# A change to a kernel

A Trainium2 kernel in Tile for eight cores. Each change is traced through the code before it is run; then its result is given, and at the end why.

## The reference

~~~python
import jax, jax.numpy as jnp
from jax import lax
import numpy as np
D_MODEL = 1024
BATCH = 1
SEQ = 2048
DEPTH = 1
GRID_W = 64
Q_BLOCK = 128
ROPE_THETA = 10000.0
EPS = 1e-6
D_MIX = D_MODEL
A_HEAD_DIM = 64
A_WIDTH = D_MIX // 2
A_HEADS = A_WIDTH // A_HEAD_DIM
A_KV_HEADS = 2
B_WIDTH = D_MIX - A_WIDTH
B_V_HEAD_DIM = 128
B_HEADS = B_WIDTH // B_V_HEAD_DIM
B_NOPE_DIM = 64
B_ROPE_DIM = 32
B_QK_DIM = B_NOPE_DIM + B_ROPE_DIM
B_Q_RANK = 384
B_KV_RANK = 256
_SIZES = (
    A_WIDTH,
    A_KV_HEADS * A_HEAD_DIM,
    A_KV_HEADS * A_HEAD_DIM,
    A_WIDTH,
    B_Q_RANK,
    B_KV_RANK,
    B_ROPE_DIM,
    B_WIDTH,
)
N_IN = int(sum(_SIZES))
_SPLITS = tuple(int(v) for v in np.cumsum(_SIZES)[:-1])
kernel_name = "hybrid_gqa_mla_parallel_groups"
def rms_norm(x, g):
    xf = x.astype(jnp.float32)
    y = xf * lax.rsqrt(jnp.mean(xf * xf, axis=-1, keepdims=True) + EPS)
    return (y * g.astype(jnp.float32)).astype(x.dtype)
def axial_rope_tables(seq_len, dim):
    rows = seq_len // GRID_W
    row = jnp.repeat(jnp.arange(rows, dtype=jnp.float32), GRID_W)
    col = jnp.tile(jnp.arange(GRID_W, dtype=jnp.float32), rows)
    half = dim // 2
    inv = 1.0 / (ROPE_THETA ** (jnp.arange(0, half, 2, dtype=jnp.float32) / half))
    ang_r = row[:, None] * inv[None, :]
    ang_c = col[:, None] * inv[None, :]
    return jnp.cos(ang_r), jnp.sin(ang_r), jnp.cos(ang_c), jnp.sin(ang_c)
def _rotate(xh, cos, sin):
    x1, x2 = jnp.split(xh, 2, axis=-1)
    return jnp.concatenate([x1 * cos - x2 * sin, x1 * sin + x2 * cos], axis=-1)
def apply_axial_rope(x, tables):
    cr, sr, cc, sc = tables
    xf = x.astype(jnp.float32)
    xr, xc = jnp.split(xf, 2, axis=-1)
    out = jnp.concatenate([_rotate(xr, cr, sr), _rotate(xc, cc, sc)], axis=-1)
    return out.astype(x.dtype)
def blocked_attention(q, k, v):
    bsz, n_heads, s_len, dk = q.shape
    n_kv = k.shape[1]
    grp = n_heads // n_kv
    dv = v.shape[-1]
    nb = s_len // Q_BLOCK
    scale = 1.0 / float(np.sqrt(dk))
    qb = q.reshape(bsz, n_kv, grp, nb, Q_BLOCK, dk).transpose(3, 0, 1, 2, 4, 5)
    def one_block(qblk):
        s = jnp.einsum('bkgqd,bksd->bkgqs', qblk, k).astype(jnp.float32) * scale
        p = jax.nn.softmax(s, axis=-1).astype(v.dtype)
        return jnp.einsum('bkgqs,bksd->bkgqd', p, v)
    out = lax.map(one_block, qb)
    out = out.transpose(1, 0, 4, 2, 3, 5)
    return out.reshape(bsz, s_len, n_heads * dv)
def setup_float32(seed: int = 0) -> dict:
    key = jax.random.key(0)
    ks = jax.random.split(key, 16)
    f32 = jnp.float32
    def w(k, shape, fan_in):
        return jax.random.normal(k, shape, f32) * (fan_in ** -0.5)
    def gain(k, shape):
        return 1.0 + 0.02 * jax.random.normal(k, shape, f32)
    return {
        "x": jax.random.normal(ks[0], (BATCH, SEQ, D_MODEL), f32),
        "norm_in": gain(ks[1], (DEPTH, D_MODEL)),
        "w_in": w(ks[2], (DEPTH, D_MODEL, N_IN), D_MODEL),
        "a_q_norm": gain(ks[3], (DEPTH, A_HEAD_DIM)),
        "a_k_norm": gain(ks[4], (DEPTH, A_HEAD_DIM)),
        "b_cq_norm": gain(ks[5], (DEPTH, B_Q_RANK)),
        "b_ckv_norm": gain(ks[6], (DEPTH, B_KV_RANK)),
        "w_uq": w(ks[7], (DEPTH, B_Q_RANK, B_HEADS * B_QK_DIM), B_Q_RANK),
        "w_ukv": w(ks[8], (DEPTH, B_KV_RANK, B_HEADS * (B_NOPE_DIM + B_V_HEAD_DIM)), B_KV_RANK),
        "b_q_norm": gain(ks[9], (DEPTH, B_QK_DIM)),
        "b_k_norm": gain(ks[10], (DEPTH, B_QK_DIM)),
        "w_out": w(ks[11], (DEPTH, D_MIX, D_MODEL), D_MIX),
    }
def reference_float32(x, norm_in, w_in, a_q_norm, a_k_norm, b_cq_norm, b_ckv_norm,
              w_uq, w_ukv, b_q_norm, b_k_norm, w_out):
    bsz, s_len, _ = x.shape
    rope_a = axial_rope_tables(s_len, A_HEAD_DIM)
    rope_b = axial_rope_tables(s_len, B_ROPE_DIM)
    h = x
    for l in range(DEPTH):
        xn = rms_norm(h, norm_in[l])
        proj = jnp.einsum('bsd,dn->bsn', xn, w_in[l])
        a_q, a_k, a_v, a_g, b_cq, b_ckv, b_kr, b_g = jnp.split(proj, _SPLITS, axis=-1)
        q = a_q.reshape(bsz, s_len, A_HEADS, A_HEAD_DIM).transpose(0, 2, 1, 3)
        k = a_k.reshape(bsz, s_len, A_KV_HEADS, A_HEAD_DIM).transpose(0, 2, 1, 3)
        v = a_v.reshape(bsz, s_len, A_KV_HEADS, A_HEAD_DIM).transpose(0, 2, 1, 3)
        q = apply_axial_rope(rms_norm(q, a_q_norm[l]), rope_a)
        k = apply_axial_rope(rms_norm(k, a_k_norm[l]), rope_a)
        y_a = blocked_attention(q, k, v)
        c_q = rms_norm(b_cq, b_cq_norm[l])
        c_kv = rms_norm(b_ckv, b_ckv_norm[l])
        qb = jnp.einsum('bsr,rn->bsn', c_q, w_uq[l]).reshape(bsz, s_len, B_HEADS, B_QK_DIM)
        kvb = jnp.einsum('bsr,rn->bsn', c_kv, w_ukv[l]).reshape(
            bsz, s_len, B_HEADS, B_NOPE_DIM + B_V_HEAD_DIM)
        k_nope, vb = jnp.split(kvb, [B_NOPE_DIM], axis=-1)
        k_rope = jnp.broadcast_to(b_kr[:, :, None, :], (bsz, s_len, B_HEADS, B_ROPE_DIM))
        kb = jnp.concatenate([k_nope, k_rope], axis=-1)
        qb = rms_norm(qb, b_q_norm[l]).transpose(0, 2, 1, 3)
        kb = rms_norm(kb, b_k_norm[l]).transpose(0, 2, 1, 3)
        qb = jnp.concatenate([qb[..., :B_NOPE_DIM],
                              apply_axial_rope(qb[..., B_NOPE_DIM:], rope_b)], axis=-1)
        kb = jnp.concatenate([kb[..., :B_NOPE_DIM],
                              apply_axial_rope(kb[..., B_NOPE_DIM:], rope_b)], axis=-1)
        vb = vb.transpose(0, 2, 1, 3)
        y_b = blocked_attention(qb, kb, vb)
        y = jnp.concatenate([y_a * jax.nn.silu(a_g), y_b * jax.nn.silu(b_g)], axis=-1)
        h = h + jnp.einsum('bsm,md->bsd', y, w_out[l])
    return h
_drawn_inputs = setup_float32
def setup_float32(seed=0):
    import zlib
    import numpy as np
    out = dict(_drawn_inputs(seed))
    spreads = {}
    factors = {'norm_in': 8.0,
     'a_q_norm': 8.0,
     'a_k_norm': 8.0,
     'b_cq_norm': 8.0,
     'b_ckv_norm': 8.0,
     'b_q_norm': 8.0,
     'b_k_norm': 8.0}
    for name, (base, spread) in spreads.items():
        noise = np.random.default_rng([zlib.crc32(name.encode()), seed]).standard_normal(out[name].shape)
        drawn = base * np.exp(spread * noise) if base else spread * noise
        out[name] = __import__('jax').numpy.asarray(drawn.astype(out[name].dtype))
    for name, factor in factors.items():
        out[name] = (out[name] * factor).astype(out[name].dtype)
    return out
def setup_inputs():
    return {k: jnp.asarray(v).astype(jnp.bfloat16) for k, v in setup_float32(0).items()}
def reference(**inputs):
    out = reference_float32(**{k: v.astype(jnp.float32) for k, v in inputs.items()})
    return jax.tree.map(lambda v: v.astype(jnp.bfloat16), out)
~~~

## The kernel

This version passes the check below.

~~~python
import numpy as np
import concourse.bass as bass
import concourse.tile as tile
from concourse import mybir
from concourse.libnrt import PhysicalAddress, get_dma_mask_from_physical, logical_to_physical_core_id
F32 = mybir.dt.float32
F16 = mybir.dt.float16
BF16 = mybir.dt.bfloat16
AF = mybir.ActivationFunctionType
ALU = mybir.AluOpType
AX = mybir.AxisListType
S = 2048
D = 1024
EPS = 1e-6
NH = 8
NB = 4
GRID_W = 64
VW = 2 * 65 + 4 * 129
def input_shard_spec():
    return {"x": (None, ("core_a", "core_b", "hbm"), None)}
def _rope_tables():
    def tab(dim):
        half = dim // 2
        inv = 1.0 / (10000.0 ** (np.arange(0, half, 2, dtype=np.float64) / half))
        tok = np.arange(S)
        row = (tok // GRID_W)[:, None] * inv[None, :]
        col = (tok % GRID_W)[:, None] * inv[None, :]
        c = np.concatenate([np.cos(row), np.cos(row), np.cos(col), np.cos(col)], 1)
        s = np.concatenate([-np.sin(row), np.sin(row), -np.sin(col), np.sin(col)], 1)
        return c, s
    ca, sa = tab(64)
    cb, sb = tab(32)
    t = np.concatenate([ca, sa, cb, sb], 1).astype(np.float32)
    return t.reshape(8, 2, 128, 192).transpose(0, 2, 1, 3).copy()
def kernel(tc, ins, outs):
    from contextlib import ExitStack
    with ExitStack() as es:
        _kernel(tc, ins, outs, es)
def _kernel(tc, ins, outs, es):
    nc = tc.nc
    groups = [list(range(8))]
    rope_d = nc.inline_tensor(_rope_tables().reshape(8 * 128, 384), name="rope_tab")
    id_d = nc.inline_tensor(np.eye(128, dtype=np.float16), name="ident16")
    import ml_dtypes
    idb_d = nc.inline_tensor(np.eye(128).astype(ml_dtypes.bfloat16), name="identb16")
    x, w_in, w_uq, w_ukv, w_out, out = ins["x"], ins["w_in"], ins["w_uq"], ins["w_ukv"], ins["w_out"], outs[0]
    cst = es.enter_context(tc.tile_pool(name="cst", bufs=1))
    wk = es.enter_context(tc.tile_pool(name="wk", bufs=2))
    ps = es.enter_context(tc.tile_pool(name="ps", bufs=1, space=bass.MemoryType.PSUM))
    PSB = {"s": 3, "p1": 2, "am": 3}
    def drop(tl):
        held_am.discard(slot_of[tl[:].name][1])
    held_am = set()
    def bank(tag, shape=(128, 512), dt=F32, hold=False):
        if tag == "am":
            i = min((k for k in range(3) if k not in held_am), key=lambda k: slots[tag][k])
            tl = ps.tile(list(shape), dt, name="bk_am", tag=f"am{i}", bufs=1)
            if hold:
                held_am.add(i)
        else:
            tl = ps.tile(list(shape), dt, name="bk_" + tag, tag=tag, bufs=PSB[tag])
            i = min(range(PSB[tag]), key=lambda k: slots[tag][k])
        nm = tl[:].name
        slots[tag][i] += 0.01
        last_use[nm] = slots[tag][i] + 0.06
        slot_of[nm] = (tag, i)
        return tl
    nc.scalar.preload_act_table_set("natural_log_exp_and_others")
    es.enter_context(tc.manual_schedule())
    free = {"pe": 0.6, "act": 0.2, "dve": 0.2, "pool": 0.5, "dma": 1.2}
    writes = {}
    last_use = {}
    stage_end = [0.0]
    def region(ap):
        pitch, n = ap.ap[0]
        off = ap.offset if isinstance(ap.offset, int) else 0
        ext = sum((c - 1) * abs(st) for st, c in ap.ap[1:]) + 1
        p0, f0 = off // pitch, off % pitch
        return p0, p0 + n, f0, f0 + ext
    def ready(ap):
        r, t = region(ap), 0.0
        for q, e in writes.get(ap.name, ()):
            if e > t and r[0] < q[1] and q[0] < r[1] and r[2] < q[3] and q[2] < r[3]:
                t = e
        return t
    def wrote(ap, e):
        w = writes.setdefault(ap.name, [])
        w.append((region(ap), e))
        if len(w) > 96:
            del w[0]
    def cols(ap):
        n = 1
        for d in ap.shape[1:]:
            n *= d
        return n
    class _Q:
        def __init__(self, eng, key):
            self._e, self._k = eng, key
        def __getattr__(self, nm):
            fn = getattr(self._e, nm)
            key = self._k
            def call(*args, **kw):
                aps = [v for v in list(args) + list(kw.values()) if isinstance(v, bass.AP)]
                outs_ = [aps[0]] + [kw[k] for k in ("accum_out",) if k in kw]
                ins_ = [v for v in aps if all(v is not o for o in outs_)]
                n = max(cols(v) for v in aps[:2])
                psum = any(v.name.startswith("bk_") for v in aps)
                wide = psum or any(v.dtype == F32 for v in aps)
                if key == "pe":
                    n = cols(kw["rhs"]) if "rhs" in kw else 128
                    d = 0.0
                elif key == "act":
                    d = 0.05 + n * 0.836e-3 + (0.093 if "accum_out" in kw else 0.0) + (0.135 if "bias" in kw and not isinstance(kw["bias"], float) else 0.0)
                elif key == "dve":
                    d = 0.068 + n * (1.042e-3 if wide else 0.522e-3)
                else:
                    d = 0.1 + n * (0.85e-3 if nm == "memset" else 2.1e-3)
                t = free[key]
                for v in ins_:
                    t = max(t, ready(v) + (0.07 if key == "pe" else 0.12))
                for v in outs_:
                    t = max(t, last_use.get(v.name, 0.0) if key == "pe" else 0.0)
                if key == "pe":
                    k = int((t - 0.6) / 3.41)
                    d = n * (0.513e-3 if tick.get(k - 1, 0) >= 3060 else 0.83e-3)
                    tick[k] = tick.get(k, 0) + n
                free[key] = e = t + d
                for v in outs_:
                    wrote(v, e)
                for v in aps:
                    if v.name in slot_of:
                        tag, i = slot_of[v.name]
                        slots[tag][i] = max(slots[tag][i], e)
                stage_end[0] = max(stage_end[0], e)
                return fn(*args, **kw)
            return call
    tick = {}
    slots = {k: [0.0] * v for k, v in PSB.items()}
    slot_of = {}
    V_, A_, P_, T_ = _Q(nc.vector, "dve"), _Q(nc.scalar, "act"), _Q(nc.gpsimd, "pool"), _Q(nc.tensor, "pe")
    SY_ = nc.sync
    def dma_in(dst, src, dur, after=-1.0):
        free["dma"] = max(free["dma"], after + 1.4) + dur
        wrote(dst, free["dma"] + 0.95)
        return SY_.dma_start(out=dst, in_=src)
    xb = cst.tile([128, 2, D], BF16, name="xb")
    gi = cst.tile([8, 128], BF16, name="gi")
    gm = cst.tile([5, 128], BF16, name="gm")
    ident = cst.tile([128, 128], F16, name="ident")
    identb = cst.tile([128, 128], BF16, name="identb")
    nc.scalar.dma_start(out=gi[:], in_=ins["norm_in"][0, :].rearrange("(j p) -> j p", p=128))
    nc.scalar.dma_start(out=identb[:], in_=idb_d[:, :])
    for t in range(2):
        dma_in(xb[:, t, :], x[0, t * 128:(t + 1) * 128, :], 0.8)
    W = cst.tile([128, 8, 2464], BF16, name="W")
    wv = w_in[0].rearrange("(j p) n -> p j n", p=128)
    def load_w(a, b, after=-1.0):
        for j in range(8):
            wrote(W[:, j, a:b], max(free["dma"], after + 1.4) + (b - a) * 0.0062 + 0.95)
        free["dma"] = max(free["dma"], after + 1.4) + (b - a) * 0.0062
        return nc.sync.dma_start(out=W[:, :, a:b], in_=wv[:, :, a:b])
    pid = nc.gpsimd.partition_id()
    rope = cst.tile([128, 2, 192], F32, name="rope")
    nc.gpsimd.dma_start(out=rope[:].rearrange("p t f -> p (t f)"), in_=rope_d[bass.ds(pid * 128, 128), :])
    nc.gpsimd.dma_start(out=gm[0:2, :], in_=ins["b_ckv_norm"][0, :].rearrange("(j p) -> j p", p=128))
    nc.gpsimd.dma_start(out=gm[2:5, :], in_=ins["b_cq_norm"][0, :].rearrange("(j p) -> j p", p=128))
    grow = cst.tile([1, 128], BF16, name="grow")
    growb = cst.tile([1, 192], BF16, name="growb")
    nc.scalar.dma_start(out=grow[:, 64:128], in_=ins["a_k_norm"][:, :])
    nc.scalar.dma_start(out=grow[:, 0:64], in_=ins["a_q_norm"][:, :])
    free["dma"] += 0.2
    load_w(512, 768)
    free["dma"] += 0.6
    load_w(0, 256)
    load_w(256, 512)
    nc.sync.dma_start(out=ident[:], in_=id_d[:, :])
    free["dma"] += 0.2
    nc.sync.dma_start(out=growb[:, 96:192], in_=ins["b_k_norm"][:, :])
    nc.sync.dma_start(out=growb[:, 0:96], in_=ins["b_q_norm"][:, :])
    load_w(1664, 1952)
    wukv = cst.tile([128, 2, 768], BF16, name="wukv")
    dma_in(wukv[:], w_ukv[0].rearrange("(j p) n -> p j n", p=128), 1.2)
    wuq = cst.tile([128, 3, 384], BF16, name="wuq")
    wo = cst.tile([128, 8, D], BF16, name="wo")
    KA = cst.tile([128, 8, 2, 256], F16, name="KA")
    KB = cst.tile([128, 8, 4, 256], F16, name="KB")
    VA = cst.tile([128, 8, 2, 130], BF16, name="VA")
    VB = cst.tile([128, 8, 2, 516], BF16, name="VB")
    kaS = cst.tile([64, 2, 256], F16, name="kaS")
    kbS = cst.tile([96, 4, 256], F16, name="kbS")
    vaS = cst.tile([128, 2, 130], BF16, name="vaS")
    vbS = cst.tile([128, 2, 516], BF16, name="vbS")
    QA = cst.tile([128, 8, 256], F16, name="QA")
    QB = cst.tile([128, 4, 256], F16, name="QB")
    SG = cst.tile([128, 2, D], F32, name="SG")
    ZA = [cst.tile([128, 2, 128], F16, name=f"ZA{i}") for i in range(2)]
    ZB = [cst.tile([128, 128], F16, name=f"ZB{i}") for i in range(2)]
    ones1 = cst.tile([1, 128], BF16, name="ones1")
    epsb = cst.tile([128, 1], F32, name="epsb")
    ONES = float(np.array([0x3C003C00], np.uint32).view(np.float32)[0])
    wz = cst.tile([128, 512], BF16, name="wz")
    V_.memset(wz[:].bitcast(F32), 0.0)
    V_.memset(epsb[:], EPS)
    def warm(n, c=512):
        pwz = bank("p1" if n > 4 else "am")
        for _ in range(n):
            T_.matmul(pwz[:, 0:c], lhsT=wz[:, 0:128], rhs=wz[:, 0:c], start=True, stop=True)
    warm(8)
    V_.memset(KA[64:128].rearrange("p a b c -> p (a b c)").bitcast(F32), ONES)
    V_.memset(ones1[:], 1.0)
    V_.memset(QA[64:128].rearrange("p a b -> p (a b)").bitcast(F32), 0.0)
    for t in range(2):
        V_.memset(vaS[:, t, :].rearrange("p (k c) -> p k c", c=65)[:, :, 64:65], -1.0)
        V_.memset(vbS[:, t, :].rearrange("p (k c) -> p k c", c=129)[:, :, 128:129], -1.0)
    def fill(ap, val):
        P_.memset(ap.bitcast(F32), val)
    cc_cm = tc.collective(replica_groups=groups, shared_outs=[KA[0:64], VA[:], VB[:], KB[0:96]], sems=4)
    cc = cc_cm.__enter__()
    sm = cc.sems
    def bcast(i, dst, src, pat):
        free["dma"] = max(free["dma"], ready(src) + 0.6) + (1.46, 1.48, 5.87, 4.37)[i]
        wrote(dst, free["dma"] + 0.35)
        return cc.remote_dma_broadcast_einops(dst, src, remote_sem=sm[i], repeat="R p f -> S p R f")
    xT = cst.tile([128, 2, 8, 128], F16, name="xT")
    gcol = cst.tile([128, 13], F32, name="gcol")
    gt = cst.tile([128, 320], F32, name="gt")
    pg = bank("s", (128, 8), BF16)
    ssx = cst.tile([128, 2], F32, name="ssx")
    rx = cst.tile([128, 2], F32, name="rx")
    lnx = cst.tile([128, 2], F32, name="lnx")
    rxs = {n: cst.tile([128, 2], F32, name=f"rx{n}") for n in (64, 256, 384)}
    nrx = cst.tile([128, 2], F32, name="nrx")
    pxt = [bank("am" if i < 3 else "s", (128, 4, 128), BF16) for i in range(4)]
    def sqx(t):
        junk = wk.tile([128, D], BF16, name="junk", tag="junk")
        A_.activation(junk[:], xb[:, t, :], AF.Square, accum_out=ssx[:, t:t + 1])
    sqx(0)
    sqx(1)
    T_.transpose(pg[:], gi[:], identb[0:8, 0:8])
    V_.tensor_copy(gcol[:, 0:8], pg[:])
    for i in range(4):
        t, j0 = i // 2, 4 * (i % 2)
        for j in range(4):
            T_.transpose(pxt[i][:, j, :], xb[:, t, (j0 + j) * 128:(j0 + j + 1) * 128], identb[:])
        if i != 1:
            V_.tensor_tensor(xT[:, t, j0:j0 + 4, :], pxt[i][:], gcol[:, j0:j0 + 4].unsqueeze(2).to_broadcast([128, 4, 128]), op=ALU.mult)
        else:
            for j in range(4):
                A_.activation(xT[:, 0, 4 + j, :], pxt[1][:, j, :], AF.Copy, scale=gcol[:, 4 + j:5 + j])
    T16 = cst.tile([128, 2, 4, 2, 96], F16, name="T16")
    def mk_tables(idx, goff, n, rdim, coff):
        no = n - rdim
        if no:
            P_.tensor_copy(T16[:, :, idx, 0, 0:no], gt[:, goff:goff + no].unsqueeze(1).to_broadcast([128, 2, no]))
        P_.tensor_tensor(T16[:, :, idx, 0, no:n], rope[:, :, coff:coff + rdim],
                         gt[:, goff + no:goff + n].unsqueeze(1).to_broadcast([128, 2, rdim]), op=ALU.mult)
        c = rdim // 4
        for a in range(2):
            for b in range(2):
                o = (2 * a + b) * c
                so = goff + no + (2 * a + 1 - b) * c
                P_.tensor_tensor(T16[:, :, idx, 1, no + o:no + o + c], rope[:, :, coff + rdim + o:coff + rdim + o + c],
                                 gt[:, so:so + c].unsqueeze(1).to_broadcast([128, 2, c]), op=ALU.mult)
    A_.activation(lnx[:], ssx[:], AF.Ln, bias=epsb[:], scale=1.0 / D)
    A_.activation(rx[:], lnx[:], AF.Exp, scale=-0.5)
    for n in (64, 256, 384):
        V_.tensor_scalar_mul(rxs[n][:], rx[:], float(1.0 / np.sqrt(n)))
    V_.tensor_scalar_mul(lnx[:], lnx[:], -0.5)
    V_.tensor_scalar_mul(nrx[:], rx[:], -1.0)
    def proj(ap, t, a, b):
        for j in range(8):
            T_.matmul(ap, lhsT=xT[:, t, j, :], rhs=W[:, j, a:b], start=(j == 0), stop=(j == 7), skip_group_check=True)
    def proj_g(ap, t, a, b):
        for j in range(8):
            T_.matmul(ap, lhsT=xT[:, t, j, :], rhs=W[:, j, a:b], start=(j == 0), stop=(j == 7), skip_group_check=True)
            if j % 2:
                yield "h"
    def rstd(ss, n, tag):
        r = wk.tile([128, n], F32, name="rstd", tag=tag)
        A_.activation(r[:], ss, AF.Ln, bias=epsb[:])
        A_.activation(r[:], r[:], AF.Exp, scale=-0.5)
        return r
    def norm_rope(src, H, Dh, rdim, idx, t, o, rr, fast=False, sb=False, sqt=None, done=None):
        no = Dh - rdim
        hs = None if sb else "h"
        sq = wk.tile([128, H, Dh], F32, name="sq", tag="sq")[:] if sqt is None else sqt.rearrange("p (h d) -> p h d", h=H)
        A_.activation(sq, src, AF.Square, scale=rxs[64][:, t:t + 1] if rr else float(Dh ** -0.5))
        yield hs, 1.2
        ss = wk.tile([128, H], F32, name="ss", tag="ss")
        V_.tensor_reduce(ss[:], sq, axis=AX.X, op=ALU.add)
        yield hs, 1.4
        r = wk.tile([128, H], F32, name="rq", tag="rq")
        A_.activation(r[:], ss[:], AF.Ln, bias=epsb[:])
        if rr:
            A_.activation(r[:], r[:], AF.Exp, scale=-0.5, bias=lnx[:, t:t + 1])
        else:
            A_.activation(r[:], r[:], AF.Exp, scale=-0.5)
        yield hs, 1.2
        E_ = V_ if fast else P_
        qn = wk.tile([128, H, Dh], F16, name="qn", tag="qn")
        (P_ if sb else V_).tensor_tensor(qn[:], src, r[:].unsqueeze(2).to_broadcast([128, H, Dh]), op=ALU.mult)
        if done is not None:
            done()
        yield None, (0.3 if sb else 1.0)
        E_.tensor_tensor(o, qn[:], T16[:, t, idx, 0, 0:Dh].unsqueeze(1).to_broadcast([128, H, Dh]), op=ALU.mult)
        t2 = wk.tile([128, H, rdim], F16, name="t2", tag="t2")
        t2v = t2[:].rearrange("p h (a b c) -> p h a b c", a=2, b=2)
        qv = qn[:, :, no:Dh].rearrange("p h (a b c) -> p h a b c", a=2, b=2)
        Ts = T16[:, t, idx, 1, no:Dh].rearrange("p (a b c) -> p a b c", a=2, b=2)
        for b in range(2):
            E_.tensor_tensor(t2v[:, :, :, b, :], qv[:, :, :, 1 - b, :], Ts[:, :, b, :].unsqueeze(1).to_broadcast([128, H, 2, rdim // 4]), op=ALU.mult)
        E_.tensor_tensor(o[:, :, no:Dh], o[:, :, no:Dh], t2[:], op=ALU.add)
        yield None, (1.3 if fast else 3.2)
    def run(g):
        for _ in g:
            pass
    def qa_half(t, g, src, fast=False):
        qo = wk.tile([128, 4, 64], F16, name="qo", tag="qo")
        yield from norm_rope(src.rearrange("p (h d) -> p h d", h=4), 4, 64, 64, 0, t, qo[:], True, fast, not fast)
        pt = bank("am", (64, 4, 128), F16)
        for h in range(4):
            T_.transpose(pt[:, h, :], qo[:, h, :], ident[:])
        if fast:
            V_.tensor_copy(QA[0:64, 4 * g:4 * g + 4, t * 128:(t + 1) * 128], pt[:])
        else:
            A_.copy(QA[0:64, 4 * g:4 * g + 4, t * 128:(t + 1) * 128], pt[:])
        yield None
    pA = bank("s", (128, 2, 256))
    for t in range(2):
        proj(pA[:, t, :], t, 512, 768)
    pg2 = bank("s", (128, 128))
    T_.matmul(pg2[:], lhsT=ones1[:], rhs=grow[:], start=True, stop=True)
    pqa = bank("p1", (128, 256))
    proj(pqa[:], 0, 0, 256)
    kv4 = pA[:].rearrange("p t (h d) -> p t h d", d=64)
    sqk = wk.tile([128, 2, 2, 64], F32, name="sqk", tag="sqk")
    for t in range(2):
        A_.activation(sqk[:, t], kv4[:, t, 0:2, :], AF.Square, scale=rxs[64][:, t:t + 1])
    A_.copy(gt[:, 64:128], pg2[:, 64:128])
    A_.activation(gt[:, 0:64], pg2[:, 0:64], AF.Copy, scale=0.125)
    mk_tables(1, 64, 64, 64, 0)
    mk_tables(0, 0, 64, 64, 0)
    gq0 = qa_half(0, 0, pqa[:], True)
    next(gq0)
    ssk = wk.tile([128, 2, 2], F32, name="ssk", tag="ssk")
    V_.tensor_reduce(ssk[:], sqk[:], axis=AX.X, op=ALU.add)
    next(gq0)
    rk = wk.tile([128, 4], F32, name="rk", tag="rk")
    A_.activation(rk[:], ssk[:].rearrange("p t h -> p (t h)"), AF.Ln, bias=epsb[:])
    for t in range(2):
        A_.activation(rk[:, 2 * t:2 * t + 2], rk[:, 2 * t:2 * t + 2], AF.Exp, scale=-0.5, bias=lnx[:, t:t + 1])
    next(gq0)
    pqb = bank("p1", (128, 256))
    proj(pqb[:], 0, 256, 512)
    kn = wk.tile([128, 2, 2, 64], F16, name="kn", tag="kn")
    V_.tensor_tensor(kn[:], kv4[:, :, 0:2, :], rk[:].rearrange("p (t h) -> p t h", t=2).unsqueeze(3).to_broadcast([128, 2, 2, 64]), op=ALU.mult)
    for t in range(2):
        A_.activation(vaS[:, t, :].rearrange("p (k c) -> p k c", c=65)[:, :, 0:64], kv4[:, t, 2:4, :], AF.Copy, scale=rx[:, t:t + 1])
    q0s = cst.tile([128, 256], F32, name="q0s")
    A_.copy(q0s[:], pqb[:])
    ko = wk.tile([128, 2, 2, 64], F16, name="ko", tag="ko")
    kt2 = wk.tile([128, 2, 2, 64], F16, name="kt2", tag="kt2")
    V_.tensor_tensor(ko[:], kn[:], T16[:, :, 1, 0, 0:64].unsqueeze(2).to_broadcast([128, 2, 2, 64]), op=ALU.mult)
    for a in range(2):
        for b in range(2):
            o, so = (2 * a + b) * 16, (2 * a + 1 - b) * 16
            V_.tensor_tensor(kt2[:, :, :, o:o + 16], kn[:, :, :, so:so + 16],
                             T16[:, :, 1, 1, o:o + 16].unsqueeze(2).to_broadcast([128, 2, 2, 16]), op=ALU.mult)
    V_.tensor_tensor(ko[:], ko[:], kt2[:], op=ALU.add)
    next(gq0)
    next(gq0)
    warm(2)
    ptk = bank("am", (64, 2, 256), F16)
    for t in range(2):
        for h in range(2):
            T_.transpose(ptk[:, h, t * 128:(t + 1) * 128], ko[:, t, h, :], ident[:])
    ka_last = A_.copy(kaS[:], ptk[:])
    pL = [bank("s", (128, 288)) for t in range(2)]
    proj(pL[0][:], 0, 1664, 1952)
    run(gq0)
    proj(pL[1][:], 1, 1664, 1952)
    n0 = bcast(0, KA[0:64].rearrange("p r k t -> p r (k t)"), kaS[:].rearrange("p k t -> p (k t)"), None)
    n1 = bcast(1, VA[:].rearrange("p r t f -> p r (t f)"), vaS[:].rearrange("p t f -> p (t f)"), None)
    DEP = mybir.DependencyInfo(mybir.DependencyClass.Sync, mybir.DependencyReason.DATA)
    i1 = load_w(1280, 1664)
    i2 = dma_in(wuq[:], w_uq[0].rearrange("(j p) n -> p j n", p=128), 0.9)
    i3 = load_w(768, 1280)
    for ii in (i1, i2, i3):
        tc.add_manual_dep(ii.ins, ka_last.ins.name, DEP, reason="loads behind the exchange")
    for z in ZA:
        fill(z[:].rearrange("p a b -> p (a b)"), 0.0)
    ssc = cst.tile([128, 2], F32, name="ssc")
    kr = cst.tile([128, 2, 32], F32, name="kr")
    sskr = cst.tile([128, 2], F32, name="sskr")
    rc = wk.tile([128, 2], F32, name="rc", tag="rc")
    cn = cst.tile([128, 2, 256], F16, name="cn")
    cT = cst.tile([128, 2, 2, 128], F16, name="cT")
    sq4 = cst.tile([128, 2, 4, 64], F32, name="sq4")
    knr = cst.tile([128, 2, 4, 64], F32, name="knr")
    krr = cst.tile([128, 2, 32], F32, name="krr")
    kr2 = cst.tile([128, 2, 32], F32, name="kr2")
    ss4 = cst.tile([128, 2, 4], F32, name="ss4")
    kb = cst.tile([128, 2, 4, 96], F16, name="kb")
    knn = cst.tile([128, 2, 4, 64], F16, name="knn")
    for t in range(2):
        sqc = wk.tile([128, 256], BF16, name="sqc", tag="junk")
        A_.activation(sqc[:], pL[t][:, 0:256], AF.Square, scale=rxs[256][:, t:t + 1], accum_out=ssc[:, t:t + 1])
    A_.activation(rc[:], ssc[:], AF.Ln, bias=epsb[:])
    for t in range(2):
        A_.activation(rc[:, t:t + 1], rc[:, t:t + 1], AF.Exp, scale=-0.5, bias=lnx[:, t:t + 1])
    pg2b = bank("am", (128, 192))
    pg3 = bank("s", (128, 5), BF16)
    T_.matmul(pg2b[:], lhsT=ones1[:], rhs=growb[:], start=True, stop=True)
    T_.transpose(pg3[:], gm[:], identb[0:5, 0:5])
    for t in range(2):
        A_.activation(cn[:, t, :], pL[t][:, 0:256], AF.Copy, scale=rc[:, t:t + 1])
    A_.copy(gcol[:, 8:13], pg3[:])
    A_.activation(gt[:, 128:224], pg2b[:, 0:96], AF.Copy, scale=float(1.0 / np.sqrt(96.0)))
    A_.copy(gt[:, 224:320], pg2b[:, 96:192])
    for t in range(2):
        A_.activation(kr[:, t, :], pL[t][:, 256:288], AF.Copy, scale=rx[:, t:t + 1])
    mk_tables(3, 224, 96, 32, 128)
    def lat():
        ptc = bank("am", (128, 2, 2, 128), F16)
        for t in range(2):
            for j in range(2):
                T_.transpose(ptc[:, t, j, :], cn[:, t, j * 128:(j + 1) * 128], ident[:])
        for j in range(2):
            A_.activation(cT[:, :, j, :], ptc[:, :, j, :], AF.Copy, scale=gcol[:, 8 + j:9 + j])
        yield None, 1.0
        for t in range(2):
            for i in range(2):
                pu = bank("am", (128, 384))
                for j in range(2):
                    T_.matmul(pu[:], lhsT=cT[:, t, j, :], rhs=wukv[:, j, i * 384:(i + 1) * 384], start=(j == 0), stop=(j == 1))
                puv = pu[:].rearrange("p (h d) -> p h d", h=2)
                A_.activation(sq4[:, t, 2 * i:2 * i + 2, :], puv[:, :, 0:64], AF.Square, scale=float(96.0 ** -0.5))
                vb_last = A_.copy(vbS[:, t, 258 * i:258 * (i + 1)].rearrange("p (k c) -> p k c", c=129)[:, :, 0:128], puv[:, :, 64:192])
                A_.copy(knr[:, t, 2 * i:2 * i + 2, :], puv[:, :, 0:64])
                yield None, 0
        i2 = load_w(1952, 2464)
        tc.add_manual_dep(i2.ins, vb_last.ins.name, DEP, reason="load behind the exchange")
        for t in range(2):
            sq3 = wk.tile([128, 32], F32, name="sq3", tag="sq3")
            A_.activation(sq3[:], kr[:, t, :], AF.Square, scale=float(96.0 ** -0.5), accum_out=sskr[:, t:t + 1])
        n2 = bcast(2, VB[:].rearrange("p r t f -> p r (t f)"), vbS[:].rearrange("p t f -> p (t f)"), None)
        P_.tensor_tensor(krr[:], kr[:], T16[:, :, 3, 0, 64:96], op=ALU.mult)
        for a in range(2):
            for b in range(2):
                o, so = (2 * a + b) * 8, (2 * a + 1 - b) * 8
                P_.tensor_tensor(kr2[:, :, o:o + 8], kr[:, :, so:so + 8], T16[:, :, 3, 1, 64 + o:64 + o + 8], op=ALU.mult)
        P_.tensor_tensor(krr[:], krr[:], kr2[:], op=ALU.add)
        fill(QB[96:128].rearrange("p a b -> p (a b)"), 0.0)
        mk_tables(2, 128, 96, 32, 128)
        yield "d", 0
        V_.tensor_reduce(ss4[:], sq4[:], axis=AX.X, op=ALU.add)
        V_.tensor_tensor(ss4[:], ss4[:], sskr[:].unsqueeze(2).to_broadcast([128, 2, 4]), op=ALU.add)
        yield None, 1.2
        r4 = rstd(ss4[:].rearrange("p t h -> p (t h)"), 8, "r4")
        r4v = r4[:].rearrange("p (t h) -> p t h", t=2)
        yield None, 0.9
        V_.tensor_tensor(knn[:], knr[:], r4v.unsqueeze(3).to_broadcast([128, 2, 4, 64]), op=ALU.mult)
        P_.tensor_tensor(kb[:, :, :, 64:96], krr[:].unsqueeze(2).to_broadcast([128, 2, 4, 32]), r4v.unsqueeze(3).to_broadcast([128, 2, 4, 32]), op=ALU.mult)
        V_.tensor_tensor(kb[:, :, :, 0:64], knn[:], T16[:, :, 3, 0, 0:64].unsqueeze(2).to_broadcast([128, 2, 4, 64]), op=ALU.mult)
        fill(KB[96:128].rearrange("p a b c -> p (a b c)"), ONES)
        yield None, 1.6
        for t in range(2):
            pt3 = bank("am", (96, 4, 128), F16)
            for h in range(4):
                T_.transpose(pt3[:, h, :], kb[:, t, h, :], ident[:])
            kb_last = A_.copy(kbS[:, :, t * 128:(t + 1) * 128], pt3[:])
            yield None, 0
        n3 = bcast(3, KB[0:96].rearrange("p r k t -> p r (k t)"), kbS[:].rearrange("p k t -> p (k t)"), None)
        i3 = dma_in(wo[:], w_out[0].rearrange("(j p) n -> p j n", p=128), 6.4)
        for ii in (i3,):
            tc.add_manual_dep(ii.ins, kb_last.ins.name, DEP, reason="loads behind the exchange")
        cc.wait_inc(sm[2], n2, acquire=[VB[:]])
        cc.wait_inc(sm[3], n3, acquire=[KB[0:96]])
        cc_cm.__exit__(None, None, None)
        yield None
    cc.wait_inc(sm[0], n0, acquire=[KA[0:64]])
    cc.wait_inc(sm[1], n1, acquire=[VA[:]])
    y = {}
    sscq = cst.tile([128, 2], F32, name="sscq")
    def cq_path(t, fast=False):
        pc = bank("am", (128, 384), hold=True)
        yield from proj_g(pc[:], t, 1280, 1664)
        A_.activation(wk.tile([128, 384], BF16, name="sqcq", tag="junk")[:], pc[:], AF.Square, scale=rxs[384][:, t:t + 1],
                      accum_out=sscq[:, t:t + 1])
        r = wk.tile([128, 1], F32, name="rcq", tag="rcq")
        A_.activation(r[:], sscq[:, t:t + 1], AF.Ln, bias=epsb[:])
        A_.activation(r[:], r[:], AF.Exp, scale=-0.5, bias=lnx[:, t:t + 1])
        cqn = wk.tile([128, 384], F16, name="cqn", tag="cqn")
        A_.activation(cqn[:], pc[:], AF.Copy, scale=r[:, 0:1])
        drop(pc)
        yield None, 2.2
        pt2 = bank("am", (128, 3, 128), F16)
        for j in range(3):
            T_.transpose(pt2[:, j, :], cqn[:, j * 128:(j + 1) * 128], ident[:])
        cqT = wk.tile([128, 3, 128], F16, name="cqT", tag="cqT")
        for j in range(3):
            A_.activation(cqT[:, j, :], pt2[:, j, :], AF.Copy, scale=gcol[:, 10 + j:11 + j])
        yield "a", 1.1
        pu = bank("am", (128, 384), hold=True)
        for j in range(3):
            T_.matmul(pu[:], lhsT=cqT[:, j, :], rhs=wuq[:, j, :], start=(j == 0), stop=(j == 2))
        yield "h"
        qo = wk.tile([128, 4, 96], F16, name="qbo", tag="qbo")
        yield from norm_rope(pu[:].rearrange("p (h d) -> p h d", h=4), 4, 96, 32, 2, t, qo[:], False, fast, done=lambda: drop(pu))
        pt = bank("am", (96, 4, 128), F16)
        for h in range(4):
            T_.transpose(pt[:, h, :], qo[:, h, :], ident[:])
        A_.copy(QB[0:96, :, t * 128:(t + 1) * 128], pt[:])
        yield "a"
    def gate(t, i):
        pgt = bank("am", hold=True)
        yield from proj_g(pgt[:], t, 768 if i == 0 else 1952, 1280 if i == 0 else 2464)
        gs = wk.tile([128, 512], F32, name="gs", tag="gs", bufs=3)
        yield "h", 0.3
        V_.tensor_scalar(gs[:], pgt[:], nrx[:, t:t + 1], 80.0, op0=ALU.mult, op1=ALU.min)
        drop(pgt)
        yield None, 1.8
        e = wk.tile([128, 512], F32, name="ge", tag="ge")
        A_.activation(e[:], gs[:], AF.Exp)
        yield None
        A_.activation(e[:], e[:], AF.Ln, bias=1.0)
        yield None
        A_.activation(e[:], e[:], AF.Exp, scale=-1.0)
        P_.tensor_tensor(SG[:, t, i * 512:(i + 1) * 512], gs[:], e[:], op=ALU.mult)
        yield None
    units = []
    for t in range(2):
        units += [("A", t, g) for g in range(4)] + [("B", t, h) for h in range(4)]
    mx = {}
    def p1_seq():
        for u, (kind, t, g) in enumerate(units):
            for uu, nm in ((2, "q0b"), (4, "kb"), (4, "cq0"), (8, "qa1"), (12, "cq1")):
                if u == uu:
                    need(nm)
            H = 2 if kind == "A" else 1
            mx[u] = wk.tile([128, H, 4], F32, name="mx", tag="mx" + kind)
            for h in range(H):
                for c in range(4):
                    pb = bank("p1")
                    if kind == "A":
                        T_.matmul(pb[:], lhsT=QA[:, 2 * g + h, t * 128:(t + 1) * 128], rhs=KA[:, 2 * c:2 * c + 2, g // 2, :], start=True, stop=True)
                    else:
                        T_.matmul(pb[:], lhsT=QB[:, g, t * 128:(t + 1) * 128], rhs=KB[:, 2 * c:2 * c + 2, g, :], start=True, stop=True)
                    V_.tensor_reduce(mx[u][:, h, c:c + 1], pb[:], axis=AX.X, op=ALU.max)
                    if h == H - 1 and c == 3:
                        z = (ZA if kind == "A" else ZB)[u % 2]
                        if kind == "A":
                            V_.tensor_reduce(z[:, :, 64:65].rearrange("p h o -> p (h o)"), mx[u][:], axis=AX.X, op=ALU.max, negate=True)
                        else:
                            V_.tensor_reduce(z[:, 96:97], mx[u][:, 0, :], axis=AX.X, op=ALU.max, negate=True)
                    yield u
            pend.append([u, free["dve"] + 0.1])
    pend = []
    done = set()
    def p1_fin(u):
        kind, t, g = units[u]
        pm = bank("am")
        z = (ZA if kind == "A" else ZB)[u % 2]
        if kind == "A":
            for h in range(2):
                T_.matmul(pm[:, h * 128:(h + 1) * 128], lhsT=z[:, h, :], rhs=ident[:], start=True, stop=True)
            A_.copy(QA[64:65, 2 * g:2 * g + 2, t * 128:(t + 1) * 128], pm[64:65, 0:256].rearrange("p (h q) -> p h q", h=2))
        else:
            T_.matmul(pm[:, 0:128], lhsT=z[:], rhs=ident[:], start=True, stop=True)
            A_.copy(QB[96:97, g, t * 128:(t + 1) * 128], pm[96:97, 0:128])
        done.add(u)
    gen = p1_seq()
    p1_over = [False]
    pulls = [0]
    ends, tot = [], 0
    for kind, t, g in units:
        tot += 8 if kind == "A" else 4
        ends.append(tot)
    wants = {ends[1]: ("q0b",), ends[3]: ("kb", "cq0"), ends[7]: ("qa1",), ends[11]: ("cq1",)}
    def fin_z(now=False):
        if pend and (now or p1_over[0] or pend[0][1] <= free["pe"]):
            p1_fin(pend.pop(0)[0])
    def pull():
        if not p1_over[0]:
            try:
                next(gen)
                pulls[0] += 1
            except StopIteration:
                p1_over[0] = True
    def p1_stall():
        return min(slots["p1"]) - free["pe"]
    def may_pull(n):
        if p1_over[0]:
            return False
        if pulls[0] in ends and any(e[0] in wants.get(pulls[0], ()) for e in jobs):
            return False
        if pulls[0] > n + 8 + 6:
            return False
        return p1_stall() < 0.15
    def must_pull(n):
        m = min(n + 3, len(steps) - 1)
        return not p1_over[0] and pulls[0] < ends[steps[m][0]]
    def S_(u, j):
        kind, t, g = units[u]
        sp = bank("s")
        P = wk.tile([128, 4, 128], BF16, name="P", tag="P", bufs=4)
        if kind == "A":
            for tt in range(2):
                T_.matmul(sp[:, tt * 256:(tt + 1) * 256], lhsT=KA[:, j, g // 2, tt * 128:(tt + 1) * 128], rhs=QA[:, 2 * g:2 * g + 2, t * 128:(t + 1) * 128], start=True, stop=True)
        else:
            for i in range(4):
                r, tt = (j * 4 + i) // 2, i % 2
                T_.matmul(sp[:, i * 128:(i + 1) * 128], lhsT=KB[:, r, g, tt * 128:(tt + 1) * 128], rhs=QB[:, g, t * 128:(t + 1) * 128], start=True, stop=True)
        A_.activation(P[:].rearrange("p h q -> p (h q)"), sp[:], AF.Exp)
        return P
    accs = {}
    yn = cst.tile([128, D], F32, name="yn")
    def PV(u, j, P):
        kind, t, g = units[u]
        if j == 0:
            accs[u] = bank("am", hold=True)
        acc = accs[u]
        for i in range(4):
            if kind == "A":
                tt, h = i // 2, i % 2
                T_.matmul(acc[:, h * 65:(h + 1) * 65], lhsT=P[:, i, :], rhs=VA[:, j, tt, (g // 2) * 65:(g // 2 + 1) * 65],
                          start=(j == 0 and i == 0), stop=(j == 7 and tt == 1), skip_group_check=True)
            else:
                kt = j * 4 + i
                T_.matmul(acc[:, 0:129], lhsT=P[:, i, :], rhs=VB[:, kt // 2, kt % 2, g * 129:(g + 1) * 129],
                          start=(kt == 0), stop=(kt == 15), skip_group_check=True)
    def fin_unit(u):
        kind, t, g = units[u]
        acc = accs[u]
        if t:
            need(f"g{t}{0 if kind == 'A' else 1}")
        if t not in y:
            y[t] = cst.tile([128, D], BF16, name=f"y{t}")
        rcp = wk.tile([128, 4], F32, name="rcp", tag="rcp")
        if kind == "A":
            av = acc[:, 0:130].rearrange("p (h c) -> p h c", c=65)
            V_.reciprocal(rcp[:, 0:2], av[:, :, 64])
            o = g * 128
            yt = wk.tile([128, 2, 64], F32, name="yt", tag="yt") if t else yn[:, o:o + 128].rearrange("p (h d) -> p h d", h=2)
            V_.tensor_tensor(yt[:] if t else yt, av[:, :, 0:64], rcp[:, 0:2].unsqueeze(2).to_broadcast([128, 2, 64]), op=ALU.mult)
            if t:
              P_.tensor_tensor(y[t][:, o:o + 128], yt[:].rearrange("p h d -> p (h d)"), SG[:, t, o:o + 128], op=ALU.mult)
        else:
            V_.reciprocal(rcp[:, 0:1], acc[:, 128:129])
            o = 512 + g * 128
            if t == 0:
              V_.tensor_scalar_mul(yn[:, o:o + 128], acc[:, 0:128], rcp[:, 0:1])
            else:
              V_.scalar_tensor_tensor(y[t][:, o:o + 128], acc[:, 0:128], rcp[:, 0:1], SG[:, t, o:o + 128], op0=ALU.mult, op1=ALU.mult)
    fin0 = fin_unit
    def fin_unit(u):
        fin0(u)
        drop(accs[u])
    yT = {}
    def y_tr(t, j0, j1):
        if t not in yT:
            yT[t] = cst.tile([128, 8, 128], BF16, name=f"yT{t}")
        pt = bank("am", (128, j1 - j0, 128), BF16)
        for j in range(j0, j1):
            T_.transpose(pt[:, j - j0, :], y[t][:, j * 128:(j + 1) * 128], identb[:])
        A_.copy(yT[t][:, j0:j1, :], pt[:])
    obs = {}
    def o_add(t, i, po):
        if t not in obs:
            obs[t] = cst.tile([128, D], BF16, name=f"ob{t}")
        V_.tensor_tensor(obs[t][:, i * 512:(i + 1) * 512], po[:], xb[:, t, i * 512:(i + 1) * 512], op=ALU.add)
    def exchange(t):
        OB = W[:, :, t * D:(t + 1) * D]
        ov = out[0].rearrange("(r t p) f -> p r t f", r=8, t=2)
        with tc.collective(replica_groups=groups, shared_outs=[OB], sems=2) as c2:
            ns = []
            for i in range(2):
                ns.append(c2.remote_dma_broadcast_einops(OB[:, :, i * 512:(i + 1) * 512], obs[t][:, i * 512:(i + 1) * 512], remote_sem=c2.sems[i], repeat="R p f -> S p R f"))
            for i in range(2):
                c2.wait_inc(c2.sems[i], ns[i], acquire=[OB[:, :, i * 512:(i + 1) * 512]])
                for q in range(2):
                    nc.sync.dma_start(out=ov[:, 4 * q:4 * q + 4, t, i * 512:(i + 1) * 512], in_=OB[:, 4 * q:4 * q + 4, i * 512:(i + 1) * 512])
    fin_cc = []
    def open_last():
        cm = tc.collective(replica_groups=groups, shared_outs=[W[:, :, D:2 * D]], sems=2)
        fin_cc.append((cm, cm.__enter__()))
    def last_exchange():
        OB = W[:, :, D:2 * D]
        cm, c2 = fin_cc[0]
        ov = out[0].rearrange("(r t p) f -> p r t f", r=8, t=2)
        for arm in tc.SwitchCoreId([mybir.EngineType.Pool, mybir.EngineType.SP]):
            me = arm.logical % 8
            phys = [logical_to_physical_core_id(arm.logical - me + r, arm.node_id_4) for r in range(8)]
            masks = [get_dma_mask_from_physical(phys[r], phys[0]) for r in range(8)]
            if me == 0:
                c2.wait_entry_barrier(synchronizes=[OB])
                total = sum(bin(m).count("1") for m in masks[1:])
                for i in range(2):
                    sl = slice(i * 512, (i + 1) * 512)
                    nc.sync.dma_start(out=ov[:, 0, 1, sl], in_=obs[1][:, sl])
                for i in range(2):
                    sl = slice(i * 512, (i + 1) * 512)
                    c2.wait_inc(c2.sems[i], total, acquire=[OB[:, 1:8, sl]])
                    nc.sync.dma_start(out=ov[:, 1:4, 1, sl], in_=OB[:, 1:4, sl])
                    nc.sync.dma_start(out=ov[:, 4:8, 1, sl], in_=OB[:, 4:8, sl])
            else:
                dst = PhysicalAddress.from_phys(phys[0], node_id=arm.node_id_4)
                for i in range(2):
                    sl = slice(i * 512, (i + 1) * 512)
                    c2.remote_dma(OB[:, me, sl], obs[1][:, sl], remote_sem=c2.sems[i], pid=dst.pnc, routing_id=dst.rid, dma_engine_mask=masks[me])
        cm.__exit__(None, None, None)
    def out0():
        need("g00")
        need("g01")
        for i in range(4):
            P_.tensor_tensor(y[0][:, i * 256:(i + 1) * 256], yn[:, i * 256:(i + 1) * 256], SG[:, 0, i * 256:(i + 1) * 256], op=ALU.mult)
            yield None
        yield None, 2.0
        y_tr(0, 0, 4)
        yield None
        y_tr(0, 4, 8)
        yield "a", 1.2
        for i in range(2):
            po = bank("am", hold=True)
            for j in range(8):
                T_.matmul(po[:], lhsT=yT[0][:, j, :], rhs=wo[:, j, i * 512:(i + 1) * 512], start=(j == 0), stop=(j == 7))
                if j % 2:
                    yield "h"
            o_add(0, i, po)
            drop(po)
            yield "a"
        exchange(0)
        yield
        yield
        open_last()
        yield
    def q1_job():
        pq = bank("am", hold=True)
        yield from proj_g(pq[:], 1, 0, 512)
        q1s = SG[:, 1, 0:512]
        y[1] = cst.tile([128, D], BF16, name="y1")
        A_.copy(q1s, pq[:])
        drop(pq)
        yield "d", 0.3
        qo = y[1][:, 0:512].bitcast(F16).rearrange("p (h d) -> p h d", h=8)
        yield from norm_rope(q1s.rearrange("p (h d) -> p h d", h=8), 8, 64, 64, 0, 1, qo, True, False, True, SG[:, 1, 512:1024])
        yield None, 2.4
        for g in range(2):
            pt = bank("am", (64, 4, 128), F16)
            for h in range(4):
                T_.transpose(pt[:, h, :], qo[:, 4 * g + h, :], ident[:])
            A_.copy(QA[0:64, 4 * g:4 * g + 4, 128:256], pt[:])
            yield None, 0
    jobs = [("q0b", qa_half(0, 1, q0s[:])), ("kb", lat()), ("cq0", cq_path(0, True)), ("g00", gate(0, 0)), ("g01", gate(0, 1)), ("qa1", q1_job()),
            ("cq1", cq_path(1)), ("g10", gate(1, 0)), ("g11", gate(1, 1))]
    state = {nm: (None if nm in ("kb", "q0b") else "a") for nm, _ in jobs}
    turn = [0]
    due = {}
    first = {"kb": ("", cn[:, 1, :]), "q0b": ("", q0s[:]), "cq0": ("", W[:, 7, 1280:1664]), "g00": ("", W[:, 7, 768:1280]), "g10": ("", W[:, 7, 768:1280]),
             "g01": ("kb", W[:, 7, 1952:2464]), "g11": ("kb", W[:, 7, 1952:2464])}
    def step_job(e):
        stage_end[0] = 0.0
        try:
            r = next(e[1])
            state[e[0]] = r[0] if isinstance(r, tuple) else r
            due[e[0]] = 0.0 if isinstance(r, tuple) and r[1] == 0 else stage_end[0] + 0.1
        except StopIteration:
            state[e[0]] = None
            jobs.remove(e)
    def work():
        held = any(state.get(e[0]) == "h" for e in jobs)
        now = free["pe"] if done else max(free["pe"], min(slots["p1"]))
        for e in jobs[:4]:
            if e[0] not in due and e[0] in first:
                if any(f[0] == first[e[0]][0] for f in jobs):
                    continue
                due[e[0]] = ready(first[e[0]][1])
            if state.get(e[0]) == "d" and 0 not in done:
                continue
            if state.get(e[0]) != "h" and min(slots["am"][k] for k in range(3) if k not in held_am) > now + 0.1:
                continue
            if not (held and state.get(e[0]) == "a") and due.get(e[0], 0.0) <= now + 0.1:
                step_job(e)
                return True
        return False
    def need(name):
        if any(e[0] == name for e in jobs):
            for e in list(jobs):
                while e in jobs and state.get(e[0]) == "h":
                    step_job(e)
            for e in list(jobs):
                while e in jobs and e[0] == name:
                    step_job(e)
    for z in ZB:
        fill(z[:], 0.0)
    steps = [(u, j) for u, (kind, t, g) in enumerate(units) for j in range(8 if kind == "A" else 4)]
    while 0 not in done:
        if pend:
            while pend[0][1] > free["pe"] and work():
                pass
            fin_z(True)
        elif min(slots["p1"]) > free["pe"] + 0.1 and work():
            pass
        else:
            pull()
    LAG = 2
    Ps = {}
    po1 = [None, None]
    tail, tail2 = [], []
    def out1(js):
        for j in js:
            for i in range(2):
                if po1[i] is None:
                    po1[i] = bank("p1")
                    T_.matmul(po1[i][:], lhsT=identb[:], rhs=xb[:, 1, i * 512:(i + 1) * 512], start=True, stop=False, skip_group_check=True)
                T_.matmul(po1[i][:], lhsT=yT[1][:, j, :], rhs=wo[:, j, i * 512:(i + 1) * 512], start=False, stop=(j == 7), skip_group_check=True)
    for n in range(len(steps) + LAG):
        if n < len(steps):
            u, j = steps[n]
            while u not in done:
                if pend:
                    fin_z(True)
                else:
                    pull()
            Ps[n] = S_(u, j)
            fin_z()
            np_, nw = 0, 0
            while True:
                if np_ < 2 and may_pull(n):
                    pull()
                    np_ += 1
                elif nw < 3 and work():
                    nw += 1
                else:
                    break
            if np_ == 0 and (must_pull(n) or pulls[0] < n + 9):
                pull()
        else:
            work()
        if n >= LAG:
            u, j = steps[n - LAG]
            PV(u, j, Ps.pop(n - LAG))
            kind, t, g = units[u]
            if j == (7 if kind == "A" else 3):
                fin_unit(u)
                if u == 7:
                    jobs.append(("out0", out0()))
                    state["out0"] = None
                if t == 1:
                    tail.append((g, g + 1, n) if kind == "A" else (4 + g, 5 + g, n))
        if p1_over[0] and n < len(steps):
            if tail2 and n >= tail2[0][2] + 2:
                a, b, m = tail2.pop(0)
                out1(range(a, b))
            if tail and n >= tail[0][2] + 2:
                a, b, m = tail.pop(0)
                y_tr(1, a, b)
                tail2.append((a, b, n))
    while tail:
        a, b, m = tail.pop(0)
        y_tr(1, a, b)
        tail2.append((a, b, 0))
    for a, b, m in tail2:
        out1(range(a, b))
    obs[1] = cst.tile([128, D], BF16, name="ob1")
    for i in range(2):
        A_.copy(obs[1][:, i * 512:i * 512 + 288], po1[i][:, 0:288])
        V_.tensor_copy(obs[1][:, i * 512 + 288:(i + 1) * 512], po1[i][:, 288:512])
    last_exchange()
~~~

## The check

Each version is built for the chip and then run in the instruction-level simulator with its race detector on. The run must end, and the outputs must be finite and agree with the reference within bounds. A version can fail by a data race, a semaphore race, a deadlock, NaN or inf, wrong values, a read of memory that it has not written, or a refusal by the build. The simulator fills memory that was never written with NaN and refuses most reads of bytes that still belong to an earlier tile. Tile gives a tile its slot at its first write; tiles of one tag take their slots in the order in which the code first writes them, while other ready work may be reordered; a deadlock over slots is found when the kernel is built.

## Change 1, to the kernel above

~~~diff
--- before.py
+++ after.py
@@ -737,7 +737,8 @@
     def q1_job():
         pq = bank("am", hold=True)
         yield from proj_g(pq[:], 1, 0, 512)
-        q1s = SG[:, 1, 0:512]
+        q1t = cst.tile([128, 512], F32, name="q1t")
+        q1s = q1t[:, 0:512]
         y[1] = cst.tile([128, D], BF16, name="y1")
         A_.copy(q1s, pq[:])
         drop(pq)
@@ -751,8 +752,8 @@
                 T_.transpose(pt[:, h, :], qo[:, 4 * g + h, :], ident[:])
             A_.copy(QA[0:64, 4 * g:4 * g + 4, 128:256], pt[:])
             yield None, 0
-    jobs = [("q0b", qa_half(0, 1, q0s[:])), ("kb", lat()), ("cq0", cq_path(0, True)), ("g00", gate(0, 0)), ("g01", gate(0, 1)), ("qa1", q1_job()),
-            ("cq1", cq_path(1)), ("g10", gate(1, 0)), ("g11", gate(1, 1))]
+    jobs = [("q0b", qa_half(0, 1, q0s[:])), ("kb", lat()), ("cq0", cq_path(0, True)), ("g00", gate(0, 0)), ("g01", gate(0, 1)), ("g10", gate(1, 0)), ("qa1", q1_job()),
+            ("cq1", cq_path(1)), ("g11", gate(1, 1))]
     state = {nm: (None if nm in ("kb", "q0b") else "a") for nm, _ in jobs}
     turn = [0]
     due = {}
@@ -863,7 +864,6 @@
     for a, b, m in tail2:
         out1(range(a, b))
     obs[1] = cst.tile([128, D], BF16, name="ob1")
-    for i in range(2):
-        A_.copy(obs[1][:, i * 512:i * 512 + 288], po1[i][:, 0:288])
-        V_.tensor_copy(obs[1][:, i * 512 + 288:(i + 1) * 512], po1[i][:, 288:512])
+    A_.copy(obs[1][:, 0:512], po1[0][:])
+    V_.tensor_copy(obs[1][:, 512:1024], po1[1][:])
     last_exchange()
~~~

### Trace

1. The hunks in order.
 - `q1_job`: `q1s` becomes a view of a new tile `q1t` [128, 512] F32 in pool `cst` (2048 bytes per partition) and is no longer `SG[:, 1, 0:512]`.
 - `jobs`: `("g10", gate(1, 0))` moves ahead of `qa1` and `cq1`. It touches `W` columns 768:1280, one held `am` bank, tags `gs` and `ge`, and `SG[:, 1, 0:512]`.
 - Tail: four split copies become `A_.copy(obs[1][:, 0:512], po1[0][:])` and `V_.tensor_copy(obs[1][:, 512:1024], po1[1][:])`.

2. Is `q1t` written before it is read? `A_.copy(q1s, pq[:])` writes all 512 columns. The Square and the Pool multiply into `qn` then read the rearranged view, [128, 8, 64], after that copy. All operands are SBUF F32 for the Pool multiply, and the PSUM read is on ScalarE. This closes on the copy.

3. Does 2 KiB fit? The `cst` bytes, large tiles first:
 - W 39424, wo 16384, KB 16384, VB 16512, KA 8192, SG 8192: 105088.
 - VA 4160, xb, xT, QA and yn 4096 each, wukv 3072, T16 3072, wuq 2304, QB 2048: 31040, so 136128.
 - kaS/kbS/vaS/vbS 5656, rope 1536, Z tiles 1536, gt 1280, wz 1024, q0s 1024: 148184.
 - lat tiles 9520, six y/yT/ob tiles 12288: 169992.
 - gi, gm, identities, gain rows, ones1 1920, and small columns near 120: 172032.

4. The `wk` slots: junk 4096, sq 3072, qn 2048, t2 2048, qo 1024, sqk 2048, kn/ko/kt2 3072, sq3 256, cqn/cqT/qbo 4608, gs 6144, ge 4096, P 4096, yt 1024. These make 37632, and small tags padded to 32 bytes add about 640, so 38272. Padding in `cst` adds about 320. The old total is about 210624 and the new one about 212672. The Trainium skill's SBUF page leaves 224 − 16, about 208 KiB, or about 212,800 bytes. The printed tiles fit with somewhat over 100 bytes to spare; only small unprinted constants could change that.

5. Can `g10` running earlier destroy something? Its last step writes `SG[:, 1, 0:512]`. In the old code that range was `q1s`; now `qa1` touches only `SG[:, 1, 512:1024]`, passed as `sqt`. The two are disjoint, and `g10` survives until `fin_unit` reads it. `y[1]` is still created in `q1_job`, which `need("qa1")` forces before unit 8. The move is covered by hunk one.

6. Could `g11` write `SG[:, 1, 512:1024]` before the Square of `qa1` overwrites it? `g11` stays behind `qa1` in the list. `qa1` begins with state "a" and due 0, so it precedes `g11`, and its proj is "h", blocking other "a" starts. After the "d" yield it waits for unit 0. `g11` waits for `kb` to leave the list, and `lat` itself yields "d", so unit 0 is done first. `g11` then needs four proj yields and further steps, while the Square is due about 0.1 after the copy and stands earlier. `g11` writes later.

7. Are W's columns right when `g10` reads them? `load_w(768, 1280)` is issued before `lat`, and `exchange(0)` reuses columns 0:1024 only in `out0`. Moving `g10` earlier moves it away from that overwrite. `open_last` concerns 1024:2048; `cq1` and `g11` remain ahead of `out0`, with the same total work before them.

8. Can held `am` banks reach three, emptying `min(...)`? An accumulator holds one. Every new holder starts from state "a", refused while a job is "h"; the gate drops its bank before yielding None. At most two are held.

9. Can three gates be inside `ge` (bufs 2) at once and lock the ACT queue? `g00`, `g01`, `g10` are now adjacent. Each proj costs 8 × 512 columns, about 2 us or more, and only one proj is open at a time. For a third `ge` the first gate would have to stay two proj lengths between its Exp and final Exp, although it has list priority and becomes due 0.1 after each ACT step. Three `gs` slots cover the longer life. A deep ACT backlog would be needed, so a small risk is left, not a shown cycle.

10. Does the tail cover `obs[1]`? Columns 0:512 come from `po1[0]` and 512:1024 from `po1[1]`, the same mapping as before. The two `p1` tiles are separate banks, so ScalarE and VectorE now read different banks. The PSUM page makes that safe; output is bf16 in SBUF. `remote_dma` and core 0's store read the slices after both writes.

11. Forecast: no printed line breaks data flow. The riskiest access is `g10`'s early write into `SG[:, 1, 0:512]`, closed by `q1s = q1t[:, 0:512]`. The tight SBUF sum and the `ge` rotation are the remaining doubts. A pass is expected.

Verdict before the run: it passes the check (chance of passing: 77 in 100).

### Result

The version passed the check.

## Why change 1 passed

A near version gave wrong values:

~~~text
AssertionError: relative error 6.981509e-01 > 2e-2
assert 0.6981509391470424 < 0.02
~~~

From that version to this one:

~~~diff
--- before.py
+++ after.py
@@ -738,5 +738,6 @@
         pq = bank("am", hold=True)
         yield from proj_g(pq[:], 1, 0, 512)
-        q1s = SG[:, 1, 0:512]
+        q1t = cst.tile([128, 512], F32, name="q1t")
+        q1s = q1t[:, 0:512]
         y[1] = cst.tile([128, D], BF16, name="y1")
         A_.copy(q1s, pq[:])
@@ -864,6 +865,5 @@
         out1(range(a, b))
     obs[1] = cst.tile([128, D], BF16, name="ob1")
-    for i in range(2):
-        A_.copy(obs[1][:, i * 512:i * 512 + 288], po1[i][:, 0:288])
-        V_.tensor_copy(obs[1][:, i * 512 + 288:(i + 1) * 512], po1[i][:, 288:512])
+    A_.copy(obs[1][:, 0:512], po1[0][:])
+    V_.tensor_copy(obs[1][:, 512:1024], po1[1][:])
     last_exchange()
~~~

The place most easily broken is `SG[:, 1, 0:512]`. `gate(1, 0)` ends with a write of that range, `P_.tensor_tensor(SG[:, t, i * 512:(i + 1) * 512], ...)`, and `fin_unit` reads it for the A units of t = 1. In the passing kernel `q1_job` borrowed the same bytes as scratch. That held because `qa1` and `cq1` stood ahead of `g10` in `jobs`, the order in which `work()` offers due jobs, so in that build the query values were dead before the gate was written.

With `g10` ahead of `qa1` the two lives can cross. `q1s = q1t[:, 0:512]` keeps them apart: `A_.copy(q1s, pq[:])`, the Square and the `qn` multiply all use the new tile, and `qa1` keeps only `SG[:, 1, 512:1024]`, which `g11` fills later.

The near version kept `q1s = SG[:, 1, 0:512]` and gave a relative error of 6.981509e-01. The other hunk of the diff copies the same columns of `po1` to the same columns of `obs[1]`, so it does not change the values. Likely the copy overwrote the finished gate, so the A half of the second token tile was multiplied by raw queries; a gate written between the copy and the `qn` read would spoil the queries instead. The message does not say which. Tile orders both accesses as the code writes them, so no race is reported and the values are simply wrong. That rule comes from the code and from Tile's dependency tracking.

On a chip. No chip run of this version is shown, and a pass in the simulator leaves that open.

The trace in hindsight. The forecast was right. Step 5 decided it: the early gate write and the query scratch no longer share `SG[:, 1, 0:512]`. Step 6 covers the half still borrowed, `SG[:, 1, 512:1024]`, where `g11` stays behind `qa1`. Recounted, the space sum of steps 3 and 4 stands: 172032 + 38272 + 320 + 2048 = 212672 of about 212,800 bytes, somewhat over 100 spare. Two side remarks are false, and neither bears on the result. Step 2 calls all operands of the Pool multiply F32, but its output `qn` is F16. Step 7 says that the same total work stands before `cq1` and `g11`; that holds for `g11`, but `cq1` now has `g10` ahead of it.

The result settles two doubts for this build: the tight SBUF total fits, and the `ge` rotation of step 9, which rested on a timing estimate and left "a small risk", does not deadlock.

To carry over. When a job that writes a buffer is moved ahead of a job that uses part of the same buffer as scratch, check that their live ranges no longer share bytes; Tile orders such accesses as written and reports no race, so the fault appears only as wrong values.
